# A change to a kernel

A Trainium2 kernel in raw Bass. Each change is traced through the code before it is run; then its result is given, and at the end why.

## The inputs

From the reference program:

~~~python
D_MODEL = 1024
BATCH = 1
SEQ = 256
DEPTH = 1
HEAD_DIM = 64
MIX_WIDTH = D_MODEL
ATT_HEADS = 8
GDN_HEADS = 8
ATT_WIDTH = ATT_HEADS * HEAD_DIM
GDN_WIDTH = GDN_HEADS * HEAD_DIM
MOBA_BLOCK = 256
MOBA_TOPK = 3
MOBA_QCHUNK = 32
GDN_CHUNK = 64
CONV_WIDTH = 4
D_FF = 4 * D_MODEL
REL_BUCKETS = 32
REL_MAX_EXACT = 16
REL_MAX_DIST = 128
EPS = 1e-6
IN_SIZES = [ATT_WIDTH, ATT_WIDTH, ATT_WIDTH, 3 * GDN_WIDTH, GDN_WIDTH, GDN_HEADS, GDN_HEADS]
IN_COLS = sum(IN_SIZES)
CONV_WIDTH_2 = D_MODEL
CONV_K = 3
RET_HEADS = 4
RET_QK_DIM = D_MODEL // RET_HEADS
RET_V_DIM = 2 * RET_QK_DIM
RET_QK = RET_HEADS * RET_QK_DIM
RET_V = RET_HEADS * RET_V_DIM
CHUNK = 128
ROPE_BASE = 10000.0
D_FF_2 = -(-8 * D_MODEL // (3 * 256)) * 256
IN_SIZES_2 = (CONV_WIDTH_2, CONV_WIDTH_2, CONV_WIDTH_2, RET_QK, RET_QK, RET_V, RET_V, D_MODEL, D_MODEL)
N_IN = sum(IN_SIZES_2)
_drawn_inputs = setup_inputs
def setup_inputs(seed=0):
    out = dict(first_inputs(seed))
    for name, value in second_inputs(seed + 1).items():
        if name != "x":
            out[name + "_2"] = value
    return out
def setup_inputs(seed=0):
    import zlib
    import numpy as np
    out = dict(_drawn_inputs(seed))
    spreads = {}
    factors = {'g_ret_2': 6.306, 'g_ffn_2': 3.732}
    for name, (base, spread) in spreads.items():
        noise = np.random.default_rng([zlib.crc32(name.encode()), seed]).standard_normal(out[name].shape)
        drawn = base * np.exp(spread * noise) if base else spread * noise
        out[name] = __import__('jax').numpy.asarray(drawn.astype(out[name].dtype))
    for name, factor in factors.items():
        out[name] = (out[name] * factor).astype(out[name].dtype)
    return out
~~~

## The kernel

This version passes the check below. Parts that the changes do not touch are left out, as marked.

~~~python
import math
from contextlib import ExitStack
import numpy as np
import concourse.bass as bass
from concourse import mybir
F32 = mybir.dt.float32
FR = mybir.dt.float32r
ALU = mybir.AluOpType
ACT = mybir.ActivationFunctionType
AXX = mybir.AxisListType.X
EPS = 1e-6
S = 256
# ... lines 13 to 16 left out
U = 2048
# ... lines 18 to 23 left out
BASE = 8
LEVELS = (8, 16, 32)
# ... lines 26 to 30 left out
def table_gdn():
# ... lines 32 to 38 left out
    for l, s in enumerate(LEVELS):
# ... lines 40 to 112 left out
        self.sem, self.at, self.strict = sem, {}, False
    def begin(self, e):
        self.e, self.n, self.met, self.arrivals = e, 0, {}, {}
    def tick(self, *names):
        self.n += 1
        for name in names:
            self.at[name] = self.n
        return 1
    def mark(self, name):
        self.at[name] = self.n
    def wait_ge(self, by, name):
        value = by.at[name] if self.strict else by.at.get(name, 1)
        if value and self.met.get(by, 0) < value:
            self.met[by] = value
            self.e.wait_ge(by.sem, value)
    def wait_dma(self, sem, value=16):
# ... lines 129 to 138 left out
def rep(a, m):
    return a.unsqueeze(1).broadcast_to([128, m, a.shape[1]])
def cols(c):
    return slice(c * 512, c * 512 + 512)
def heads(a):
    return a.rearrange("p (h n) -> p h n", n=64)
# ... lines 145 to 150 left out
def place(k):
    c = k % 4 // 2 * 128
    return k // 4 * 2 + k % 2, slice(c, c + 128)
# ... lines 154 to 158 left out
def memory(nc, top):
    M = Memory()
    def sb(stack, name, shape, dt=F32):
        return stack.enter_context(nc.sbuf_tensor("t_" + name, shape, dt))
    M.banks = top.enter_context(nc.psum_tensor("banks", [128, 8, 512], F32))
    M.bank = [M.banks[:, i, :] for i in range(8)]
    M.raw = sb(top, "raw", [128, RR, U])
    M.wh = sb(top, "wh", [128, HR, U], FR)
    M.wl = sb(top, "wl", [128, HR, U], FR)
    M.hx = sb(top, "hx", [128, 8, 2, S], FR)
    M.hh, M.hl = M.hx[:, :, 0, :], M.hx[:, :, 1, :]
    M.x = sb(top, "x", [128, 2, D])
    M.xt = sb(top, "xt", [128, 2, D])
    M.ident = sb(top, "ident", [128, 128])
    M.small = sb(top, "small", [128, 256])
    st = M.st = sb(top, "st", [128, 128])
    M.half = sb(top, "half", [128, 128])
    hold = sb(top, "hold", [128, 2048])
    M.wbc = hold[:, 0:1024]
    M.rest = M.wbc.rearrange("p (i n) -> p i n", i=2)
    M.junk, M.junk2 = hold[:, 1024:1536], hold[:, 1536:2048]
    M.ms, M.mp, M.part, M.xpart = st[:, 0:2], st[:, 2:4], st[:, 4:8], st[:, 8:12]
    M.lg, M.sp = st[:, 16:24], st[:, 24:32]
    M.mv, M.rs = st[:, 40:44].rearrange("p (n w) -> p n w", w=2), st[:, 44:46]
    with ExitStack() as p1:
# ... lines 184 to 187 left out
        M.dU = sb(p1, "dU", [128, 16, 128])
        M.AT = hold[:].rearrange("p (s n) -> p s n", n=128)
# ... lines 190 to 193 left out
        M.ng8 = kb[:, 0, 0:384]
        M.X = cin1[:, 0:1024].rearrange("p (s n) -> p s n", s=16)
        M.sq = cin1[:, 0:2048]
        M.zz = cin1[:, 2048:3072].rearrange("p (t n) -> p t n", t=2)
        M.nearby = M.xt[:].rearrange("p t (s n) -> p (t s) n", n=128)
        M.XT = M.xt[:, 0, :].rearrange("p (s n) -> p s n", n=64)
        fold = tab[:, 7:10, :].rearrange("p a n -> p (a n)")
        M.levels = [fold[:, 64 * l:64 * l + 64] for l in range(len(LEVELS))]
        M.same64, M.eye64 = fold[:, 192:256], fold[:, 256:320]
        M.kT = cout1[:, 0:1024].rearrange("p (j s) -> p j s", j=4)
        M.kq = cout1[:, 1024:3072].rearrange("p (j c w n) -> p j c w n", j=4, c=2, w=2)
        M.kd = tm[:, 0, 0:512]
        M.triu, M.nstrict, M.ones, M.near, M.same, delta, M.cap = (tab[:, i, :] for i in range(7))
        M.delta = delta[:, 0:BASE]
        M.oh = cout1[0:32, 0:384]
        M.ng = cout1[0:8, 512:896]
        M.rb = cout1[0:32, 1024:1032]
        M.rrow = cout1[0:8, 1280:1664]
        M.ab = M.dU[:, 0:2, :].rearrange("p a n -> p (a n)")
        M.sa, M.eb = (gs[:, i:i + 16].rearrange("p (c h) -> p c h", c=2) for i in (0, 16))
        M.sa1, M.eb1, M.sn = gs[:, 0:16], gs[:, 16:32], gs[:, 32:48]
        M.ea, M.beta, M.graw, M.gcum = gs[:, 48:56], gs[:, 56:72], gs[:, 72:88], gs[:, 88:104]
        M.eg, M.kdx, M.rn, M.so = gs[:, 104:120], gs[:, 120:136], gs[:, 136:168], gs[:, 176:192]
        M.ab_ = M.ng8[:, 0:128].rearrange("p (s i) -> p s i", i=BASE)
        M.xc = M.ng8[:, 128:256].rearrange("p (s i) -> p s i", i=BASE)
        M.pr = M.ng8[:, 256:384].rearrange("p (s i) -> p s i", i=BASE)
        M.co = M.sq[:, 1024:2048]
        M.Ug = [heads(kb[:, g, :]) for g in range(2)]
        M.zt = cout1[:, 0:1024].rearrange("p (c n) -> p c n", c=2)
        M.vn, M.S1 = tm[:, 1, 0:512], tm[:, 1, 512:768]
        M.o_all = M.sq[:, 0:1024].rearrange("p (c n) -> p c n", c=2)
        M.qs, M.r1 = M.sq[:, 1024:1536], M.sq[:, 1536:2048]
        M.osq = kb[:].rearrange("p c n -> p (c n)")
# ... lines 227 to 237 left out
        M.up = sb(p2, "up", [128, 2, 512])
        M.tail = sb(p2, "tail", [128, 2, 512])
        M.rl = sb(p2, "rl", [128, 2, 512])
        M.sqb = sb(p2, "sqb", [128, 2, 512])
        M.mh = sb(p2, "mh", [128, 6, S], FR)
        M.ml = sb(p2, "ml", [128, 6, S], FR)
    with ExitStack() as p3:
        M.ya = sb(p3, "ya", [128, 2, D])
        M.Dm = sb(p3, "Dm", [128, 4, 512])
        M.vv = sb(p3, "vv", [128, 2, 512])
# ... lines 248 to 258 left out
        M.gt = sb(p3, "gt", [128, 4, S])
        M.rt = sb(p3, "rt", [128, 2, 512])
        M.ry = sb(p3, "ry", [128, 4, S])
        M.rh = sb(p3, "rh", [128, 4, S], FR)
        M.rlo = sb(p3, "rlo", [128, 4, S], FR)
        M.sg = sb(p3, "sg", [128, 2, 2, 512])
        M.gh = sb(p3, "gh", [128, 8, S], FR)
        M.gl_ = sb(p3, "gl_", [128, 8, S], FR)
        M.bn = sb(p3, "bn", [128, 2, 8])
    with ExitStack() as p4:
        M.gl = sb(p4, "gl", [128, 2, 512])
        M.gsum = sb(p4, "gsum", [128, 2, 512])
        M.usum = sb(p4, "usum", [128, 2, 512])
        M.gtail = sb(p4, "gtail", [128, 2, 512])
        M.utail = sb(p4, "utail", [128, 2, 512])
        M.fh = sb(p4, "fh", [128, 4, S], FR)
        M.fl = sb(p4, "fl", [128, 4, S], FR)
    return M
def build(nc, A, out):
    with ExitStack() as top:
        M = memory(nc, top)
        PE, AC, DV, PO = (Line(top.enter_context(nc.semaphore(n + "_done"))) for n in ("pe", "act", "dve", "pool"))
# ... lines 281 to 285 left out
        at = {}
        H, W = (M.hh, M.hl), (M.wh, M.wl)
        bank, st, gs, tab, ident = M.bank, M.st, M.gs, M.tab, M.ident
# ... lines 289 to 293 left out
        def tensor(e):
# ... lines 295 to 297 left out
            def take(tile, b=None):
                if b is None:
                    b = 4 + turn[0] % 4
                    turn[0] += 1
                at[tile] = b
                return b
            def opened(b):
                if free[b]:
                    q.wait_ge(*free[b])
            def drain(b, by, name):
                free[b] = (by, name)
            def next_unit():
                i = unit[0]
                unit[0] += 1
                return i
            def all_of(by, name):
                return lambda k: q.wait_ge(by, name)
            def transpose(o, i):
                q.wait_dma(LD["ident"])
                return e.transpose(o, i, ident[:])
            def b_unit(tile, arrived, by, name, kind="B", k_outer=False, mid=None, halved=False):
                b, i = take(tile), next_unit()
# ... lines 320 to 323 left out
                opened(b)
# ... lines 325 to 345 left out
            def wide_unit(tile, arrived, by, name, mid=None, pair=None):
                if pair is None:
                    turn[0] += turn[0] % 2
                b, i = take(tile, pair), next_unit()
                if pair is None:
                    take((tile, 1))
# ... lines 352 to 354 left out
                opened(b)
                opened(b + 1)
                for k in range(8):
                    arrived(k)
                    for w in range(2):
                        for c in range(2):
                            wk = slice(k * 256 + c * 128, k * 256 + c * 128 + 128)
# ... lines 362 to 373 left out
            def a_unit(kind, name, act, arrived, ks, outs, first, last, hooks={}):
# ... lines 375 to 384 left out
                for n_, (t, kk) in enumerate(order):
                    arrived(ks[kk])
                    if first and t not in met:
                        met.add(t)
                        for b in outs[t]:
                            opened(b)
# ... lines 391 to 422 left out
            def c_block(name, arrived, drains, mid=None, banks=(None, None)):
                outs = [[take((name, t), banks[t])] for t in range(2)]
# ... lines 425 to 430 left out
            def turn_x(g):
                bs = [take(("turn", g, p)) for p in range(4)]
                for b in bs:
                    opened(b)
# ... lines 435 to 445 left out
            def between(g, drains):
# ... lines 447 to 449 left out
                for t in range(2):
                    bs = [take(("turn", g, t, 0), 2 * t), take(("turn", g, t, 1), 2 * t + 1),
                          take(("turn", g, t, 2)), take(("turn", g, t, 3))]
                    for p, b in enumerate(bs):
                        opened(b)
# ... lines 455 to 459 left out
                    bo = take(("first", g, t))
                    opened(bo)
# ... lines 462 to 477 left out
            b = take("bias", 0)
            opened(b)
# ... lines 480 to 485 left out
            def token_major(w):
                for c in range(2):
                    b = take(("tm", w, c), 2 * w + c if w < 2 else None)
                    opened(b)
# ... lines 490 to 497 left out
            for u in range(6):
                b_unit(("conv", u), x_in, AC, ("cin", u), k_outer=u == 0, halved=u == 0,
                       mid=queries_and_keys if u == 5 else None)
                if u == 0:
                    b = take("gates")
                    opened(b)
# ... lines 504 to 507 left out
                elif u == 1:
                    b = take("sums")
                    opened(b)
# ... lines 511 to 515 left out
                elif u == 3:
                    for g in range(4):
                        b = take(("decay", g), g)
                        opened(b)
# ... lines 520 to 527 left out
            for c in range(2):
                for w, (src, name) in enumerate(((M.tm[:, c, 512:1024], ("nk", c)), (M.kb[:, c, :], ("kb", c)),
                                                 (M.tm[:, c, 0:512], ("nq", c)))):
                    b = take(("kT", c, w))
                    opened(b)
                    q.wait_ge(DV, name)
                    for a in range(4):
                        m = transpose(bank[b][:, a * 128:a * 128 + 128], src[:, a * 128:a * 128 + 128])
# ... lines 536 to 538 left out
            def att_scores(p):
                bs = [take(("S", 2 * p + w)) for w in range(2)]
                q.wait_ge(AC, ("qk", 3))
                for b in bs:
                    opened(b)
                for w, b in enumerate(bs):
                    r = slice(64 * w, 64 * w + 64)
                    e.matmul(bank[b][:, 0:128], M.qT[r, p, 0:128], M.kTa[r, p, 0:128], start=True, stop=True)
                for w, b in enumerate(bs):
                    r = slice(64 * w, 64 * w + 64)
                    e.matmul(bank[b][:, 128:384], M.qT[r, p, 128:256], M.kTa[r, p, :], start=True,
                             stop=True).then_inc(q.sem, q.tick(("S", 2 * p + w)))
                    drain(b, DV, ("P", 2 * p + w))
            def att_turn(p):
                for h in (2 * p, 2 * p + 1):
                    b = take(("Pt", h))
                    opened(b)
                    q.wait_ge(DV, ("Pn", h))
                    for i in range(3):
                        m = transpose(bank[b][:, i * 128:i * 128 + 128], M.Ps[h % 4][:, i * 128:i * 128 + 128])
                    m.then_inc(q.sem, q.tick(("Pt", h)))
                    drain(b, AC, ("PT", h))
            def att_out(p):
                b = take(("PV", p), 3)
                opened(b)
                q.wait_ge(AC, ("PT", 2 * p + 1))
                q.wait_ge(AC, ("va", 1))
                for i, (o, n) in enumerate((((0, 256), (0, 256)), ((128, 256), (256, 384)))):
                    for h in (2 * p, 2 * p + 1):
                        p0 = 64 * (h % 2)
                        m = e.matmul(bank[b][p0:p0 + 64, o[0]:o[1]], M.va[:, i, h * 64:h * 64 + 64],
                                     M.PTs[h % 4][:, n[0]:n[1]], start=i == 0, stop=i == 1)
                m.then_inc(q.sem, q.tick(("PV", p)))
                drain(b, DV, ("ol", p))
            for g in range(0, 8, 2):
                bs = [take(("KQ", g + w)) for w in range(2)]
                q.wait_ge(AC, ("kT", 1, 2))
                s0 = 8 * (g // 4) + 4 * (g % 4 // 2)
                for b in bs:
                    opened(b)
                for i in range(2):
                    for w, b in enumerate(bs):
                        c, h = (s0 + w + 2 * i) // 8, (s0 + w + 2 * i) % 8
                        p0 = 64 * w
                        m = e.matmul(bank[b][:, i * 256:i * 256 + 256],
                                     M.kT[p0:p0 + 64, h // 2, c * 128:c * 128 + 128],
                                     M.kq[p0:p0 + 64, h // 2, c, :, :].rearrange("p w n -> p (w n)"),
                                     start=True, stop=True)
                        if i == 1:
                            m.then_inc(q.sem, q.tick(("KQ", g + w)))
                for w, b in enumerate(bs):
                    drain(b, DV, ("dq", g + w))
            b_unit(("qk", 2), x_in, AC, ("qk", 2))
            b_unit(("qk", 3), x_in, AC, ("qk", 3))
            q.wait_ge(DV, "spread")
            for i in range(2):
                opened(i)
                e.matmul(bank[i][:], M.same, M.sq[:, i * 512:i * 512 + 512], start=True,
                         stop=True).then_inc(q.sem, q.tick(("co", i)))
                drain(i, AC, ("co", i))
            att_scores(0)
            c_block("va", x_in, [(AC, ("va", t)) for t in range(2)], banks=(2, 3))
            q.mark("w_in read")
            def blocks(b, i, left, right):
                for a in range(2):
                    p = slice(64 * a, 64 * a + 64)
                    m = e.matmul(bank[b][p, i * 64:i * 64 + 64], left(p), right(p), start=True, stop=True)
# ... lines 606 to 655 stand in the diff
                opened(b)
                for h in range(8):
                    for a in range(2):
                        p = slice(64 * a, 64 * a + 64)
                        m = e.matmul(bank[b][p, h * 64:h * 64 + 64], M.XT[p, 8 * c + h, :],
                                     rhs[p, h * 64:h * 64 + 64], start=h == 0, stop=h == 7, skip_group_check=True)
                m.then_inc(q.sem, q.tick(("v", c)))
            def cross(c):
                b = take(("cross", c))
                opened(b)
                q.wait_ge(AC, ("y1", c))
                for h in range(8):
                    m = e.matmul(bank[b][64:128, h * 64:h * 64 + 64], M.AT[0:64, 8 * c + h, 64:128],
                                 M.vn[0:64, h * 64:h * 64 + 64], start=True, stop=True)
                m.then_inc(q.sem, q.tick(("cross", c)))
                drain(b, DV, ("zt", c))
            def mend(c):
                q.wait_ge(DV, ("zt", c))
                b = solved[c]
                for h in range(8):
                    m = e.matmul(bank[b][64:128, h * 64:h * 64 + 64], M.XT[64:128, 8 * c + h, :],
                                 M.zt[64:128, c, h * 64:h * 64 + 64], start=False, stop=True, skip_group_check=True)
                m.then_inc(q.sem, q.tick(("vm", c)))
                drain(b, AC, ("v", c))
            q.wait_ge(AC, ("X", len(LEVELS), 1))
            q.wait_ge(PO, ("vb", 1))
            solve(0, M.tm[:, 0, 1024:1536])
            att_out(3)
            cross(0)
            q.mark("attention")
            def after_state():
                b = take("s1")
                opened(b)
                q.wait_ge(AC, ("v", 0))
                q.wait_ge(PO, "kd")
                for h in range(8):
                    p0 = 64 * (h % 2)
                    m = e.matmul(bank[b][p0:p0 + 64, (h // 2) * 64:(h // 2) * 64 + 64], M.kd[:, h * 64:h * 64 + 64],
                                 M.vn[:, h * 64:h * 64 + 64], start=True, stop=True)
                m.then_inc(q.sem, q.tick("s1"))
                drain(b, AC, "s1")
                b = take("o0")
                opened(b)
                q.wait_ge(DV, ("dq", 7))
                for h in range(8):
                    m = e.matmul(bank[b][:, h * 64:h * 64 + 64], M.dU[:, h, :], M.vn[:, h * 64:h * 64 + 64],
                                 start=True, stop=True)
                m.then_inc(q.sem, q.tick("o0"))
                drain(b, DV, "oa")
                for which in range(2):
                    bs = [take(("onto", which, w)) for w in range(2)]
                    for b in bs:
                        opened(b)
                    q.wait_ge(AC, "s1")
                    for j in range(4):
                        for w, b in enumerate(bs):
# ... lines 712 to 721 left out
            def turn_y(c):
                b = take(("ty", c))
                opened(b)
# ... lines 725 to 730 left out
            def last_outputs():
                b = take("o1")
                opened(b)
# ... lines 734 to 750 left out
            def turn_up():
                for u in range(2):
                    b = take(("f", u))
                    opened(b)
# ... lines 755 to 780 left out
            def scores(h):
                b = take(("sc", h), h)
                opened(b)
# ... lines 784 to 807 left out
            def turn_merged(cb):
                for p in (2 * cb, 2 * cb + 1):
                    b = take(("mt", p))
                    opened(b)
# ... lines 812 to 821 left out
            for h in range(4):
# ... lines 823 to 827 left out
                bs = [take(("rv", h, n), None if h else n) for n in range(2)]
                for n, b in enumerate(bs):
                    opened(b)
# ... lines 831 to 844 left out
                for u in range(2):
                    b = take(("rtt", h, u))
                    opened(b)
# ... lines 848 to 868 left out
            for tile in ("fg", "fu"):
                turn[0] += turn[0] % 2
                first[tile] = take((tile, 0))
                take((tile, 0, 1))
            def turn_tile(t):
                for p, b in enumerate((0, 1, 2, 3) if t else (0, 1, first["fu"], first["fu"] + 1)):
                    take(("turn", "ffn", t, p), b)
                    opened(b)
# ... lines 877 to 891 left out
            for t in range(2):
                ts_ = slice(t * 128, t * 128 + 128)
                for tile, b, i in pairs:
                    h = i % HR
                    if t == 0:
                        q.wait_ge(AC, ("hi", i))
                        opened(b)
                        opened(b + 1)
                    else:
                        q.wait_ge(DV, ("lo", i))
                    for k in range(8):
                        q.wait_ge(DV, ("xl", "ffn", t, k))
                        for w in range(t + 1):
                            for c in range(2):
                                wk = slice(k * 256 + c * 128, k * 256 + c * 128 + 128)
# ... lines 907 to 929 left out
        def scalar(e):
# ... lines 931 to 933 left out
            def hi(upto):
                while done[0] < min(upto + 1, len(PLAN)):
# ... lines 936 to 938 left out
                    n = 1024 if PLAN[i][0] == "Z" else U
# ... lines 940 to 942 left out
                    e.copy(M.wh[:, h, 0:n], M.raw[:, r, 0:n]).then_inc(q.sem, q.tick(("hi", i)))
            def next_unit():
                hi(unit[0] + AHEAD)
                unit[0] += 1
            def hi_halves():
# ... lines 948 to 952 left out
                for p in range(2):
                    e.copy(M.wh[:, i % HR, p * 1024:p * 1024 + 1024],
# ... lines 955 to 984 left out
            def between(g, w, taken, dst):
# ... lines 986 to 1005 left out
                for t in range(2):
                    q.wait_ge(PE, ("first", g, t))
                    e.copy(dst[:, t, :], bank[at["first", g, t]][:]).then_inc(q.sem, q.tick(taken(t)))
# ... lines 1009 to 1019 left out
            e.copy(M.ab, bank[at["ab"]][:, 0:S]).then_inc(q.sem, q.tick("ab"))
# ... lines 1021 to 1025 left out
            def token_major(w):
                for c in range(2):
                    b = at["tm", w, c]
                    q.wait_ge(PE, ("tm", w, c))
                    e.copy(M.tm[:, c, w * 512:w * 512 + 512], bank[b][:]).then_inc(q.sem, q.tick(("tm", w, c)))
# ... lines 1031 to 1036 left out
            for u in range(6):
# ... lines 1038 to 1042 left out
                e.copy(M.cin[:, 2 * u:2 * u + 2, 3:], halves(bank[at["conv", u]][:])).then_inc(
# ... lines 1044 to 1060 left out
                    e.activation(M.sn, M.sn, ACT.Ln, bias=1.0).then_inc(q.sem, q.tick("sn2"))
                elif u == 1:
                    q.wait_ge(DV, "gc")
                    e.activation(M.eg, M.gcum, ACT.Exp).then_inc(q.sem, q.tick("eg"))
                    q.wait_ge(DV, "kdx0")
                    e.activation(M.kdx, M.kdx, ACT.Exp).then_inc(q.sem, q.tick("kdx"))
                else:
                    if u == 2:
                        silu_of(0)
                    silu_of(u - 1)
                    if u == 5:
                        silu_of(5)
            def qk(u):
                next_unit()
                q.wait_ge(PE, ("qk", u))
                e.activation((M.qT, M.kTa)[u // 2][:, 2 * (u % 2):2 * (u % 2) + 2, :], halves(bank[at["qk", u]][:]),
                             ACT.Copy, scale=(0.125, 1.0)[u // 2]).then_inc(q.sem, q.tick(("qk", u)))
            next_unit()
            token_major(2)
            next_unit()
            for c in range(2):
                q.wait_ge(PE, ("z", c))
                e.activation(M.zz[:, c, :], bank[at["z", c]][:], ACT.Silu).then_inc(q.sem, q.tick(("zz", c)))
            q.wait_ge(DV, ("dU", 3))
            e.activation(M.dU[:], M.dU[:], ACT.Exp).then_inc(q.sem, q.tick("dexp"))
            qk(0)
            for c in range(2):
                for w, dst in enumerate((M.kT[:, :, c * 128:c * 128 + 128], M.kq[:, :, c, 0, :], M.kq[:, :, c, 1, :])):
                    q.wait_ge(PE, ("kT", c, w))
                    e.copy(dst, quarters(bank[at["kT", c, w]][:])).then_inc(q.sem, q.tick(("kT", c, w)))
            qk(1)
            qk(2)
            qk(3)
            def att_exp(h):
                nm, sm = (gs[:, 192 + 4 * (h % 4) + a:194 + 4 * (h % 4) + a] for a in (0, 2))
                q.wait_ge(DV, ("nm", h))
                for i, (lo, hi_) in enumerate(((0, 128), (128, 384))):
                    e.activation(M.Ps[h % 4][:, lo:hi_], M.Ps[h % 4][:, lo:hi_], ACT.Exp, bias=nm[:, i:i + 1],
                                 accum_out=sm[:, i:i + 1]).then_inc(q.sem, q.tick(("exp", h)))
            def att_turn(p):
                for h in (2 * p, 2 * p + 1):
                    q.wait_ge(PE, ("Pt", h))
                    if p >= 2:
                        q.wait_ge(PE, ("PV", p - 2))
                    e.copy(M.PTs[h % 4], bank[at["Pt", h]][:, 0:384]).then_inc(q.sem, q.tick(("PT", h)))
            def att_out(p):
                q.wait_ge(PE, ("PV", p))
                q.wait_ge(PE, "w_in read")
                e.copy(M.hh[:, p, :], bank[3][:, 0:256]).then_inc(q.sem, q.tick(("oh", p)))
            for i in range(2):
                q.wait_ge(PE, ("co", i))
                e.copy(M.co[:, i * 512:i * 512 + 512], bank[i][:]).then_inc(q.sem, q.tick(("co", i)))
            next_unit()
            att_exp(0)
            att_exp(1)
            for c in range(2):
# ... lines 1117 to 1148 stand in the diff
                    q.wait_ge(PE, "o0")
                e.copy(M.vn[0:64, :], bank[at["v", c]][0:64, :]).then_inc(q.sem, q.tick(("y1", c)))
            def second_half(c):
                q.wait_ge(PE, ("vm", c))
                e.copy(M.vn[64:128, :], bank[at["v", c]][64:128, :]).then_inc(q.sem, q.tick(("v", c)))
            first_half(0)
            att_out(3)
            next_unit()
            q.mark("attention")
            second_half(0)
            next_unit()
            q.wait_ge(PE, "s1")
            e.copy(M.S1, bank[at["s1"]][:, 0:256]).then_inc(q.sem, q.tick("s1"))
            def gated_norm(c, name):
                q.wait_ge(DV, name)
                e.activation(M.osq[:, c * 512:c * 512 + 512], M.o_all[:, c, :], ACT.Square,
                             scale=0.125).then_inc(q.sem, q.tick(("osq", c)))
            def turn_y(c):
                q.wait_ge(PE, ("ty", c))
                e.copy(M.hh[:, 4:8, c * 128:c * 128 + 128], quarters(bank[at["ty", c]][:])).then_inc(
                    q.sem, q.tick(("yh", c)))
            gated_norm(0, "oa")
            first_half(1)
            hi(unit[0] + AHEAD)
            second_half(1)
            turn_y(0)
            gated_norm(1, "o1")
            next_unit()
            hi_halves()
            next_unit()
            turn_y(1)
            between("mlp", par("pre_mlp"), lambda t: ("up", t), M.up)
            def tail(i):
                q_ = i % 2
                q.wait_ge(PE, ("f", i))
                if i >= 4:
                    q.wait_ge(DV, ("fs", i - 2))
                e.copy(halves(M.tail[:, q_, :]), both(M.banks, at["f", i], 1)).then_inc(q.sem, q.tick(("tail", i)))
            def leading(i):
                q_, r = i % 2, i % 3
                q.wait_ge(DV, ("sqb", i))
                if i >= 3:
                    q.wait_ge(PE, (("down", i - 3), 1))
                e.copy(M.mh[:, 2 * r:2 * r + 2, :].rearrange("p a s -> p (a s)"), M.sqb[:, q_, :]).then_inc(
                    q.sem, q.tick(("mh", i)))
            for i in range(2, 16):
                next_unit()
                if i == 2:
                    leading(0)
                    leading(1)
                tail(i)
                leading(i)
                next_unit()
                if i == 9:
                    q.wait_ge(DV, "sp0")
                    e.activation(M.sp, M.sp, ACT.Exp).then_inc(q.sem, q.tick("sp1"))
# ... lines 1205 to 1213 left out
            def rest(tile, seen):
# ... lines 1215 to 1219 left out
                e.copy(halves(M.rest[:, s, :]), both(M.banks, at[tile], 1)).then_inc(q.sem, q.tick((tile, "rest")))
            for i in range(4):
# ... lines 1222 to 1228 left out
                e.copy(M.yh[:, 2 * i:2 * i + 2, :], M.cv[:, i % 2]).then_inc(q.sem, q.tick(("cyh", i)))
                q.wait_ge(DV, ("D1", i))
                e.activation(M.Dm[:, i, :], M.Dm[:, i, :], ACT.Exp).then_inc(q.sem, q.tick(("D", i)))
            for h in range(4):
                next_unit()
                rest(("rot", h, 0), ("turned", h - 1, 0) if h else ("gcs", 3))
                next_unit()
                rest(("rot", h, 1), ("turned", h - 1, 1) if h else ("gbs", 3))
                if h == 0:
                    for k in range(4):
                        next_unit()
                    for t in range(2):
                        for c in range(2):
                            q.wait_ge(PE, (("wa", 3), t))
                            e.copy(M.ya[:, t, cols(c)], bank[2 * t + c][:]).then_inc(q.sem, q.tick(("ya", t, c)))
# ... lines 1244 to 1259 left out
            for h in range(4):
                if h:
                    next_unit()
                    next_unit()
                    for t in range(2):
                        q.wait_ge(PE, (("vv", h), t))
                        q.wait_ge(PE, ("rv", h - 1, 1))
                        e.copy(M.vv[:, t, :], bank[at[("vv", h), t]][:]).then_inc(q.sem, q.tick(("vv", h, t)))
                for u in range(2):
                    if h:
                        next_unit()
                    rest(("g", h, u), ("gsm", h - 1, u) if h else ("turned", 3, u))
# ... lines 1272 to 1280 left out
                for u in range(2):
# ... lines 1282 to 1284 left out
                    e.copy(M.rh[:, 2 * u:2 * u + 2, :], M.ry[:, 2 * u:2 * u + 2, :]).then_inc(
# ... lines 1286 to 1290 left out
            for t in range(2):
                q.wait_ge(PE, (("wr", 4, 1), t))
                q.wait_ge(PE, ("rtt", 3, 1))
                e.copy(M.rt[:, t, :], bank[2 * t + 1][:]).then_inc(q.sem, q.tick(("yr1", t)))
            def turn_merged(cb):
                for p in (2 * cb, 2 * cb + 1):
                    q.wait_ge(PE, ("mt", p))
                    e.copy(M.gh[:, 2 * p:2 * p + 2, :], halves(bank[at["mt", p]][:])).then_inc(
# ... lines 1299 to 1318 left out
            for i in range(11):
# ... lines 1320 to 1324 left out
                e.copy(halves(M.gtail[:, q_, :]), both(M.banks, at["fg", i], 1)).then_inc(q.sem, q.tick(("gtail", i)))
# ... lines 1326 to 1329 left out
                e.copy(halves(M.utail[:, q_, :]), both(M.banks, at["fu", i], 1)).then_inc(q.sem, q.tick(("utail", i)))
# ... lines 1331 to 1333 left out
                e.copy(M.fh[:, 2 * q_:2 * q_ + 2, :].rearrange("p a s -> p (a s)"), M.gl[:, q_, :]).then_inc(
# ... lines 1335 to 1346 left out
        def vector(e):
# ... lines 1348 to 1350 left out
            def lo(upto):
                while done[0] < min(upto + 1, len(PLAN)):
# ... lines 1353 to 1355 left out
                    n = 1024 if PLAN[i][0] == "Z" else U
# ... lines 1357 to 1360 left out
            def next_unit():
                lo(unit[0] + AHEAD)
                unit[0] += 1
            def lo_half(p):
# ... lines 1365 to 1368 left out
                a = slice(p * 1024, p * 1024 + 1024)
                e.tensor_tensor(M.wl[:, i % HR, a], M.raw[:, i % RR, a], M.wh[:, i % HR, a].bitcast(F32),
                                ALU.subtract).then_inc(q.sem, q.tick(("lo", i, p), *[("lo", i)] * p))
            def tt(o, a, b, op, *names):
                return e.tensor_tensor(o, a, b, op).then_inc(q.sem, q.tick(*names))
# ... lines 1374 to 1460 left out
            for u in range(6):
                next_unit()
                if u == 5:
# ... lines 1464 to 1466 left out
                    e.tensor_reduce(M.rn, heads(M.sq), AXX, ALU.add).then_inc(q.sem, q.tick("rn0"))
# ... lines 1468 to 1476 left out
                if u == 0:
                    q.wait_ge(PE, "gates")
                    pv = halves(bank[at["gates"]][:, 0:256])
                    tt(M.sa, pv[:, :, 112:120], rep(par("dt_bias"), 2), ALU.add, "sa")
# ... lines 1481 to 1491 left out
                    stt(M.graw.rearrange("p (c h) -> p c h", c=2), M.sn.rearrange("p (c h) -> p c h", c=2), -1.0,
                        rep(M.ea, 2), ALU.mult, ALU.mult, "graw")
# ... lines 1494 to 1509 left out
            for c in range(2):
                q.wait_ge(AC, ("tm", 1, c))
                tt(heads(M.tm[:, c, 512:1024]), heads(M.tm[:, c, 512:1024]), bc(rk[:, c, :], 64), ALU.mult, ("nk", c))
                q.wait_ge(q, ("nk", c))
                tt(heads(M.kb[:, c, :]), heads(M.tm[:, c, 512:1024]), bc(M.beta[:, 8 * c:8 * c + 8], 64), ALU.mult,
                   ("kb", c))
            next_unit()
            for c in range(2):
                tt(heads(M.tm[:, c, 0:512]), heads(M.tm[:, c, 0:512]), bc(rq[:, c, :], 64), ALU.mult, ("nq", c))
            q.wait_ge(AC, "dexp")
            tt(M.AT, M.dU[:], rep(M.nstrict, 16), ALU.mult, "dS")
            next_unit()
            next_unit()
            def att_scores(h):
                nm = gs[:, 192 + 4 * (h % 4):194 + 4 * (h % 4)]
                parts = ((0, 128), (128, 384))
                P = M.Ps[h % 4]
                q.wait_ge(PE, ("S", h))
                if h >= 4:
                    q.wait_ge(PE, ("Pt", h - 4))
                q.wait_dma(LD[f"T{h}"], 32)
                tt(P, bank[at["S", h]][:, 0:384], M.Ts[h % 4], ALU.add, ("P", h))
                q.wait_ge(q, ("P", h))
                for i, (l, r) in enumerate(parts):
                    e.tensor_reduce(nm[:, i:i + 1], P[:, l:r], AXX, ALU.max).then_inc(q.sem, q.tick(("nm0", h)))
                q.wait_ge(q, ("nm0", h))
                ts(nm, nm, -1.0, None, ALU.mult, None, ("nm", h))
            def att_norm(h):
                sm = gs[:, 194 + 4 * (h % 4):196 + 4 * (h % 4)]
                q.wait_ge(AC, ("exp", h))
                e.reciprocal(sm, sm).then_inc(q.sem, q.tick(("sm", h)))
                q.wait_ge(q, ("sm", h))
                for i, (l, r) in enumerate(((0, 128), (128, 384))):
                    ts(M.Ps[h % 4][:, l:r], M.Ps[h % 4][:, l:r], sm[:, i:i + 1], None, ALU.mult, None, ("Pn", h))
            def att_out(p):
                q.wait_ge(AC, ("oh", p))
                tt(M.hl[:, p, :], bank[3][:, 0:256], M.hh[:, p, :].bitcast(F32), ALU.subtract, ("ol", p))
            for g in range(8):
                s0 = 8 * (g // 4) + 4 * (g % 4 // 2) + g % 2
                v = bank[at["KQ", g]][:].rearrange("p (i w n) -> p i w n", i=2, w=2)
                a_, du = M.AT[:, s0:s0 + 3:2, :], M.dU[:, s0:s0 + 3:2, :]
                q.wait_ge(PE, ("KQ", g))
                q.wait_ge(q, "dS")
                tt(a_, v[:, :, 0, :], a_, ALU.mult, ("AT", g))
                tt(du, v[:, :, 1, :], du, ALU.mult, ("dq", g))
            next_unit()
            q.wait_ge(q, ("AT", 7))
            tt(M.nearby, M.AT, rep(M.near, 16), ALU.mult, "near")
            q.wait_ge(q, "near")
            blocks = M.nearby.rearrange("p s (b i) -> p s b i", i=BASE)
            for n in (8, 4, 2):
                tt(blocks[:, :, 0:n, :], blocks[:, :, 0:n, :], blocks[:, :, n:2 * n, :], ALU.add, ("fold", n))
                q.wait_ge(q, ("fold", n))
            tt(M.ab_, blocks[:, :, 0, :], blocks[:, :, 1, :], ALU.add, "ab_")
            q.wait_ge(q, "ab_")
            tt(M.sq[:, 0:1024].rearrange("p (n j) -> p n j", j=BASE), bc(M.ng8[:, 0:128], BASE), rep(M.delta, 128),
               ALU.mult, "spread")
            next_unit()
            tt(M.AT, M.AT, rep(ident[:], 16), ALU.add, "A")
            att_scores(0)
            att_scores(1)
            next_unit()
            att_norm(0)
            att_norm(1)
            co4 = M.co.rearrange("p (s i j) -> p s i j", i=BASE, j=BASE)
            q.wait_ge(AC, ("co", 1))
            e.tensor_copy(M.xc, rep(M.delta, 16)).then_inc(q.sem, q.tick(("xc0", 0)))
            for j in range(BASE - 1):
                n = BASE - 1 - j
                q.wait_ge(q, ("xc0", j))
                tt(M.pr[:, :, 0:n], co4[:, :, j + 1:, j], M.xc[:, :, j:j + 1].broadcast_to([128, 16, n]), ALU.mult,
                   ("pr", j))
                q.wait_ge(q, ("pr", j))
                tt(M.xc[:, :, j + 1:], M.xc[:, :, j + 1:], M.pr[:, :, 0:n], ALU.add, ("xc0", j + 1))
            q.wait_ge(q, ("xc0", BASE - 1))
            tt(M.XT.rearrange("p s (b i) -> p s b i", i=BASE),
# ... lines 1586 to 1607 stand in the diff
            att_out(3)
            to_second_half(0)
            next_unit()
            q.mark("attention")
            q.wait_ge(PE, "o0")
            e.tensor_copy(M.o_all[:, 0, :], bank[at["o0"]][:]).then_inc(q.sem, q.tick("oa"))
            eg1 = M.eg[:, 8:16].rearrange("p (j w) -> p j w", w=2)
            for which, dst in enumerate((M.r1, M.qs)):
                for w in range(2):
                    q.wait_ge(PE, ("onto", which, w))
                    tt(heads(dst).rearrange("p (j w) n -> p j w n", w=2)[:, :, w, :],
                       heads(bank[at["onto", which, w]][:, 0:256]), bc(eg1[:, :, w], 64), ALU.mult, ("onto", which, w))
                if which == 0:
                    q.wait_ge(q, ("onto", 0, 1))
                    q.wait_ge(PO, ("vb", 1))
                    tt(M.r1, M.tm[:, 1, 1024:1536], M.r1, ALU.subtract, "r1")
            next_unit()
            def gated_norm(c):
                o, so = M.o_all[:, c, :], M.so[:, c * 8:c * 8 + 8]
                q.wait_ge(AC, ("osq", c))
                e.tensor_reduce(so, heads(M.osq[:, c * 512:c * 512 + 512]), AXX, ALU.add).then_inc(
                    q.sem, q.tick(("so0", c)))
                q.wait_ge(q, ("so0", c))
                ts(so, so, EPS, None, ALU.add, None, ("so1", c))
                if c:
                    lo_half(0)
                q.wait_ge(PO, ("so", c))
                tt(heads(o), heads(o), bc(so, 64), ALU.mult, ("on", c))
                q.wait_ge(q, ("on", c))
                q.wait_ge(PO, ("zw", 1))
                tt(o, o, M.zz[:, c, :], ALU.mult, ("y", c))
            def turn_y(c):
                ts_ = slice(c * 128, c * 128 + 128)
                q.wait_ge(AC, ("yh", c))
                tt(M.hl[:, 4:8, ts_], quarters(bank[at["ty", c]][:]), M.hh[:, 4:8, ts_].bitcast(F32), ALU.subtract,
                   ("yl", c))
            gated_norm(0)
            to_second_half(1)
            lo(unit[0] + AHEAD)
            turn_y(0)
            q.wait_ge(PE, "o1")
            q.wait_ge(q, ("onto", 1, 1))
            tt(M.o_all[:, 1, :], bank[at["o1"]][:], M.qs, ALU.add, "o1")
            next_unit()
            gated_norm(1)
            lo_half(1)
            next_unit()
            turn_y(1)
            between("mlp", par("pre_mlp"), LD["post_mix"])
            q.mark("mlp")
            def square(i):
                q_, r = i % 2, i % 3
                rl = halves(M.rl[:, q_, :])
                q.wait_ge(PE, ("f", i))
                if i < 2:
                    e.tensor_copy(M.rl[:, q_, :], bank[at["f", i]]).then_inc(q.sem, q.tick(("fs", i)))
# ... lines 1664 to 1743 left out
            def rotate(h, w):
# ... lines 1745 to 1753 left out
                tt(halves(M.ra[:, w, 0, :]), v, rep(M.rope[:, 0, :], 2), ALU.mult, ("ra", h, w))
                tt(halves(M.ra[:, w, 1, :]), v, rep(M.rope[:, 1, :], 2), ALU.mult, ("rb", h, w), ("turned", h, w))
# ... lines 1756 to 1903 left out
        def gpsimd(e):
            q = PO
            q.begin(e)
            def tt(o, a, b, op, *names):
                return e.tensor_tensor(o, a, b, op).then_inc(q.sem, q.tick(*names))
# ... lines 1909 to 1914 left out
            def load_T(h):
                skew, dst = A["skew"], M.Ts[h % 4]
# ... lines 1917 to 1919 left out
                e.dma_start(dst[:, 128:384], bass.AP(skew.tensor, h * 128 * 384 + 127,
                                                     [[383, 128], [1, 256]])).then_inc(LD[f"T{h}"], 16)
                e.dma_start(dst[:, 0:128], bass.AP(skew.tensor, h * 128 * 384 + 255,
# ... lines 1923 to 1939 left out
            for c in range(2):
                o = heads(M.tm[:, c, 1024:1536])
# ... lines 1942 to 1944 left out
            for c in range(2):
                z = heads(M.zz[:, c, :])
                q.wait_ge(AC, ("zz", c))
                q.wait_dma(LD["small"])
                tt(z, z, rep(par("gdn_w"), 8), ALU.mult, ("zw", c))
            q.wait_ge(AC, ("kT", 1, 2))
            q.wait_ge(AC, "kdx")
            tt(heads(M.kd), heads(M.tm[:, 0, 512:1024]), bc(M.kdx[:, 0:8], 64), ALU.mult, "kd")
# ... lines 1953 to 1975 left out
            for h in range(4):
                for w, dst in enumerate((M.qr, M.kr)):
                    va, vb = halves(M.ra[:, w, 0, :]), halves(M.ra[:, w, 1, :])
                    q.wait_ge(DV, ("rb", h, w))
                    tt(dst[:, 2 * h, :], va[:, 0], vb[:, 1], ALU.subtract, ("rot0", h, w))
                    tt(dst[:, 2 * h + 1, :], va[:, 1], vb[:, 0], ALU.add, ("rot", h, w))
# ... lines 1982 to 2000 left out
        def sync(e):
# ... lines 2002 to 2004 left out
            def weights(i):
# ... lines 2006 to 2008 left out
                n = 1024 if PLAN[i][0] == "Z" else U
# ... lines 2010 to 2015 left out
            for t in range(2):
                for by, a in ((AC, slice(0, 384)), (DV, slice(384, 1024))):
# ... lines 2018 to 2030 left out
def kernel(**inputs):
# ... lines 2032 to 2034 left out
    W = np.empty((len(PLAN), 128, U), np.float32)
    for i, u in enumerate(PLAN):
        w = g[u[1]][0]
        if u[0] == "B":
            W[i] = w[:, u[2]:u[2] + 256].reshape(8, 128, 256).transpose(1, 0, 2).reshape(128, U)
# ... lines 2040 to 2042 left out
        elif u[0] == "C":
            W[i] = w[128 * u[3]:128 * u[3] + 512, u[2]:u[2] + 512].reshape(4, 128, 512).transpose(1, 0, 2).reshape(128, U)
        else:
            W[i] = w[128 * u[2]:128 * u[2] + 256, :].reshape(2, 128, 1024).transpose(1, 0, 2).reshape(128, U)
# ... lines 2047 to 2067 left out
    A = {n: nc.dram_tensor("in_" + n, a.shape, F32, kind="ExternalInput").ap() for n, a in arrays.items()}
    A["skew"] = nc.dram_tensor("skew", [8, 128, 384], F32, kind="Internal").ap()
    A["scr"] = nc.dram_tensor("scr", [8, 384], F32, kind="Internal").ap()
# ... lines 2071 to 2074 left out
~~~

## The check

Each version is built for the chip and then run in the instruction-level simulator with its race detector on. The run must end, and the outputs must be finite and agree with the reference within bounds. A version can fail by a data race, a semaphore race, a deadlock, NaN or inf, wrong values, a read of memory that it has not written, or a refusal by the build. The simulator fills memory that was never written with NaN and refuses most reads of bytes that still belong to an earlier tile.

## Change 1, to the kernel above

~~~diff
--- before.py
+++ after.py
@@ -606,50 +606,41 @@
                 return m
             att_turn(0)
             att_scores(1)
-            for g in range(2):
-                b = take(("Xt", g), g)
-                opened(b)
-                q.wait_ge(DV, "XT")
-                for i in range(8):
-                    m = blocks(b, i, lambda p: M.XT[p, 8 * g + i, :], lambda p: M.eye64[p, :])
-                m.then_inc(q.sem, q.tick(("Xt", g)))
-                drain(b, AC, ("X", 0, g))
             att_out(0)
             for l in range(len(LEVELS)):
+                by_turn = DV if l == 1 else AC
                 for g in range(2):
                     b = take(("U", l, g), (2 * l + g) % 3)
                     opened(b)
-                    q.wait_ge(AC, ("X", l, g))
+                    q.wait_ge(AC if l else DV, ("X", l, g))
                     q.wait_ge(DV, "A")
                     for i in range(8):
                         m = blocks(b, i, lambda p: M.AT[p, 8 * g + i, p], lambda p: M.X[p, 8 * g + i, :])
                     m.then_inc(q.sem, q.tick(("U", l, g)))
                     drain(b, DV, ("Ug", l, g))
-                    if l:
+                    if l == 2:
                         b = take(("Xi", l, g))
                         opened(b)
                         for i in range(8):
                             m = blocks(b, i, lambda p: M.X[p, 8 * g + i, :], lambda p: M.eye64[p, :])
                         m.then_inc(q.sem, q.tick(("Xi", l, g)))
                         drain(b, AC, ("XT", l, g))
-                if l < 2:
-                    att_turn(l + 1)
-                    att_scores(l + 2)
+                if l:
+                    att_out(l)
                 for g in range(2):
                     b = take(("R", l, g))
                     opened(b)
                     q.wait_ge(DV, ("Ug", l, g))
                     if l:
-                        q.wait_ge(AC, ("XT", l, g))
+                        q.wait_ge(by_turn, ("XT", l, g))
                     for i in range(8):
                         u, x = lambda p: M.Ug[g][p, i, :], lambda p: M.XT[p, 8 * g + i, :]
                         m = blocks(b, i, u, x) if l == len(LEVELS) - 1 else blocks(b, i, x, u)
                     m.then_inc(q.sem, q.tick(("R", l, g)))
                     drain(b, AC, ("X", l + 1, g))
+                att_turn(l + 1)
                 if l < 2:
-                    att_out(l + 1)
-                else:
-                    att_turn(3)
+                    att_scores(l + 2)
             solved = [None, None]
             def solve(c, rhs):
                 b = solved[c] = take(("v", c))
@@ -1117,32 +1108,28 @@
                 q.wait_ge(PE, ("va", c))
                 e.copy(M.va[:, c, :], bank[at["va", c]][:]).then_inc(q.sem, q.tick(("va", c)))
             att_turn(0)
-            for g in range(2):
-                q.wait_ge(PE, ("Xt", g))
-                e.copy(M.X[:, 8 * g:8 * g + 8, :], heads(bank[at["Xt", g]][:])).then_inc(q.sem, q.tick(("X", 0, g)))
-                att_exp(2 + g)
+            att_exp(2)
             att_out(0)
+            att_exp(3)
             for l in range(len(LEVELS)):
-                if l:
+                if l == 2:
                     for g in range(2):
                         q.wait_ge(PE, ("Xi", l, g))
                         e.copy(M.XT[:, 8 * g:8 * g + 8, :], heads(bank[at["Xi", l, g]][:])).then_inc(
                             q.sem, q.tick(("XT", l, g)))
-                        if (l, g) == (1, 0):
-                            next_unit()
-                if l < 2:
-                    att_turn(l + 1)
+                if l:
+                    att_out(l)
                 dst = M.XT if l == len(LEVELS) - 1 else M.X
                 for g in range(2):
                     q.wait_ge(PE, ("R", l, g))
                     e.copy(dst[:, 8 * g:8 * g + 8, :], heads(bank[at["R", l, g]][:])).then_inc(
                         q.sem, q.tick(("X", l + 1, g)))
-                    if l < 2:
-                        att_exp(2 * l + 4 + g)
+                att_turn(l + 1)
                 if l < 2:
-                    att_out(l + 1)
-                else:
-                    att_turn(3)
+                    att_exp(2 * l + 4)
+                    att_exp(2 * l + 5)
+                if l == 1:
+                    next_unit()
             def first_half(c):
                 q.wait_ge(PE, ("v", c))
                 if c:
@@ -1586,22 +1573,37 @@
                M.xc.unsqueeze(2).broadcast_to([128, 16, 8, BASE]),
                M.same64.rearrange("p (b i) -> p b i", i=BASE).unsqueeze(1).broadcast_to([128, 16, 8, BASE]),
                ALU.mult, "XT")
+            def turned(dst, src, g, name):
+                a = slice(8 * g, 8 * g + 8)
+                e.transpose(dst[:, a, :].rearrange("p s n -> p (s n)"),
+                            src[:, a, :].rearrange("p s n -> p (s n)")).then_inc(q.sem, q.tick(name))
+            def masked(l, g):
+                q.wait_ge(PE, ("U", l, g))
+                tt(M.Ug[g], heads(bank[at["U", l, g]][:]), rep(M.levels[l], 8), ALU.mult, ("Ug", l, g))
+            q.wait_ge(q, "XT")
+            for g in range(2):
+                turned(M.X, M.XT, g, ("X", 0, g))
             att_scores(2)
+            masked(0, 0)
             att_scores(3)
+            masked(0, 1)
             att_norm(2)
             att_norm(3)
-            for l in range(len(LEVELS)):
-                for g in range(2):
-                    q.wait_ge(PE, ("U", l, g))
-                    tt(M.Ug[g], heads(bank[at["U", l, g]][:]), rep(M.levels[l], 8), ALU.mult, ("Ug", l, g))
+            att_out(0)
+            for l in (1, 2):
+                att_scores(2 * l + 2)
+                if l == 1:
+                    for g in range(2):
+                        q.wait_ge(AC, ("X", 1, g))
+                        turned(M.XT, M.X, g, ("XT", 1, g))
+                att_scores(2 * l + 3)
+                masked(l, 0)
+                att_norm(2 * l + 2)
+                masked(l, 1)
+                att_norm(2 * l + 3)
                 att_out(l)
                 if l == 1:
                     next_unit()
-                if l < 2:
-                    for h in (2 * l + 4, 2 * l + 5):
-                        att_scores(h)
-                    for h in (2 * l + 4, 2 * l + 5):
-                        att_norm(h)
             def to_second_half(c):
                 q.wait_ge(PE, ("cross", c))
                 e.tensor_copy(M.zt[64:128, c, :], bank[at["cross", c]][64:128, :]).then_inc(q.sem, q.tick(("zt", c)))
~~~

### Trace

1. Hunks in order.
 - PE: the `("Xt", g)` matmul turn (banks 0, 1) goes. `U(0,g)` now waits `DV ("X", 0, g)`. `Xi` stays for l = 2 only. `att_out(l)` moves between U and R for l ≥ 1. `R(1,g)` waits `by_turn` = DV. `att_turn(l + 1)` and `att_scores(l + 2)` follow R.
 - ACT: the copies to `M.X` at level 0 and the level-1 `XT` copies go. `att_exp` and `att_out` are reordered. `next_unit()` moves from between the two `Xi(1)` copies to the end of l = 1, behind `att_exp(6)` and `att_exp(7)`.
 - DVE: `turned` (a vector transpose) writes `M.X` at level 0 and `M.XT` at level 1. `masked` replaces the inner loop. Scores, masks and norms interleave; `next_unit()` stays after `att_out(1)`.

2. Values of `turned`. The Trainium skill's VectorE page says the vector transpose works in separate 32×32 blocks, while `M.X[p, s, :]` holds 64×64 tiles. Does that lose off-diagonal blocks? At level 0, `same64` with `BASE` 8 makes `M.XT` diagonal in 8×8 blocks. After `LEVELS[0]` = 8 the blocks of `X(1)` are 16 wide. Both lie inside 32×32 diagonal blocks, and zero blocks transpose to zero. At l = 2 the blocks are 32 wide and the matmul turn remains. The operands are fp32 SBUF views of 128 × 512, and both start at partition 0. The values hold.

3. Aliases. `M.X` is `cin1[:, 0:1024]`, the same bytes as `M.sq[:, 0:1024]`, which PE reads for `("co", i)`. DVE executed `q.wait_ge(AC, ("co", 1))` before building `xc`, and ACT's copy waits for PE's `("co", 1)`, so the readers are finished. `M.co` is the upper half and is untouched. `q.wait_ge(q, "XT")` precedes the first `turned`.

4. `M.XT` rewritten at level 1 while PE may read it? `turned(M.XT, M.X, g, ...)` waits `AC ("X", 1, g)`, and that copy waits `PE ("R", 0, g)`, the last reader of those slots. ACT's later write of `M.X` waits `R(1,g)`, which waits `DV ("XT", 1, g)`; thus the transpose has read its source. Closed.

5. Rotating banks, with r the bank of S0: Pt0, Pt1 = r+2, r+3; S2, S3 = r, r+1; R00, R01 = r+2, r+3; Pt2, Pt3 = r, r+1; S4, S5 = r+2, r+3; R10, R11 = r, r+1; Pt4, Pt5 = r+2, r+3; S6, S7 = r, r+1; Xi20, Xi21 = r+2, r+3; R20, R21 = r, r+1; Pt6, Pt7 = r+2, r+3; v0 = r. Each has a drain before reuse: S4 waits `AC ("X", 1, 0)`, R10 waits PT2, S6 waits `X(2,0)`, Xi20 waits PT4, R20 waits P6. U uses banks 0, 1, 2, 0, 1, 2; U(1,0) on bank 2 waits `AC ("va", 0)`. Two takes are gone, so the parity that `wide_unit` adjusts is unchanged.

6. Progress, first level. DVE: X0, scores(2), masked(0,0), scores(3), masked(0,1), norm(2), norm(3), out(0). ACT: PT0, PT1, exp(2), oh0, exp(3), X(1,0), X(1,1). PE: Pt0, Pt1, S2, S3, PV0, U, R. `exp(3)` needs nm3, which needs U(0,0); PE reaches that without ACT beyond PT1. No cycle.

7. Level 1. DVE: scores(4), XT(1), scores(5), masked(1,0), norm(4), masked(1,1), norm(5), out(1), `next_unit()`, then scores(6). ACT: PT2, PT3, exp(4), exp(5), oh1, X(2,0), X(2,1), PT4, PT5, exp(6), exp(7), `next_unit()`. Up to out(1) every wait is met. Then `att_exp(6)` needs `q.wait_ge(DV, ("nm", 6))`, and nm6 comes from `att_scores(6)`, behind DVE's `next_unit()`. What does that call need?

8. DVE's `next_unit` runs `lo(unit[0] + AHEAD)`. The low part is `raw - wh`, as `lo_half` shows, and `wh` is written by ACT's `hi`, which ticks `("hi", i)`. So `lo(i)` must follow `hi(i)`; the wait itself stands in left-out lines. Both sides use the same formula, so the n-th calls match. Are the two level-1 calls the same ordinal?

9. Count forward. ACT: 1 before the u loop and 6 in it if it has one each (lines left out), 2 around `token_major(2)`, 4 in `qk`, 1 before `att_exp(0)`, so the level call is the 15th. This agrees with 1 unit for `ab`, 6 conv units, 4 qk units and two units each for z and va. DVE prints 6 + 1 + 2 + 1 + 1 + 1 = 12, which would make its level call the 13th, two behind; lines 1374 to 1460 and 1494 to 1509 are left out and may hold the missing ones.

10. That disagreement is resolved from the other end. After the level call ACT has `next_unit` after `att_out(3)`, another after `second_half(0)`, `hi(unit[0] + AHEAD)`, one `next_unit`, `hi_halves()`, one `next_unit`. DVE has one after `att_out(3)`, one after "r1", `lo(unit[0] + AHEAD)`, one after "o1", `lo_half(0)` and `lo_half(1)`, one more. The sequences pair off call for call, and `hi_halves` and the `lo_half` calls handle one unit in halves, so they must name the same i. With equal counts after the level call, the counts at it are equal too.

11. So the cycle is: DVE `lo(i)` waits for ACT `hi(i)`; ACT's `hi(i)` is queued behind `att_exp(6)`, which waits for nm6; nm6 is queued behind DVE's `lo(i)`. The queues issue in order, as the skill's TensorE page states strict FIFO for ACT and DVE. Before the change, ACT's call stood between the `Xi(1)` copies, ahead of `att_exp(6)`, so it depended only on PE.

12. Remaining places. `gs` slots: nm6 reuses h % 4 = 2 after norm(2). `Ps` reuse waits `PE ("Pt", h - 4)`, and `PTs` reuse waits `PV`. Level 2 and the solve keep their old waits.

13. Forecast: data, banks and transposes look ordered and right. The moved ACT `next_unit()` closes a two-engine cycle that holds on every schedule, so a deadlock at the end of level 1 is expected. The residual doubt is the left-out `lo` lines and the hidden unit count.

Verdict before the run: it deadlocks (chance of passing: 14 in 100).

### Result

The version deadlocked.

~~~text
DeadlockException: Deadlock detected!
simulate(): machine quiescent with 18 timeline(s) still parked — deadlock:
  Core 0: DVE waits for ACT, ACT waits for DVE.
  Core 0: DVE is stuck at I-1891 (TensorTensor, kernel.py:1346): act_done (Sem101) is 111 and must be >= 116. ACT I-709 (Activation, kernel.py:1089) would add 1, but ACT is stuck at it; 387 more instructions w
~~~

## Trying a fix

Step 11 names this cycle. DVE's stuck TensorTensor is in `lo`; ACT's Activation is in `att_exp`. From 111, `att_exp(6)` and `att_exp(7)` tick 112 to 115, and the `hi` copy behind them is likely the awaited 116. Moving ACT's call ahead breaks the cycle.

~~~diff
--- before.py
+++ after.py
@@ -1125,10 +1125,10 @@
                     e.copy(dst[:, 8 * g:8 * g + 8, :], heads(bank[at["R", l, g]][:])).then_inc(
                         q.sem, q.tick(("X", l + 1, g)))
+                if l == 1:
+                    next_unit()
                 att_turn(l + 1)
                 if l < 2:
                     att_exp(2 * l + 4)
                     att_exp(2 * l + 5)
-                if l == 1:
-                    next_unit()
             def first_half(c):
                 q.wait_ge(PE, ("v", c))
~~~

ACT now reaches `hi` after the `X(2, g)` copies, whose waits need only DVE work up to `masked(1, 1)`, ahead of DVE's `next_unit()`. `lo` can then finish and `att_scores(6)` can supply `nm6`. The number of calls stays the same. The main risk is a value or ordering fault in level 2 or the solve that the deadlock hid; the printed waits show none. Chance of passing: 88 in 100.

The patched version passed the check.

The run confirms that moving ACT's `next_unit()` ahead of `att_exp(6)` ends the deadlock; the patched version was not run on a chip. The waits inside `hi` stand in left-out lines, so only the run shows that they are met at the new place. This cures the fault and adds no wait. It gives up the change's placement of the call behind heads 6 and 7 and keeps the rest. A slot between `att_turn(l + 1)` and `att_exp(2 * l + 4)` would also break the printed cycle. The hunks passed together, so no single one is proven alone.

## Why change 1 failed

The deciding rule comes from the code, with the in-order ACT and DVE queues stated on the Trainium skill's TensorE page: a refill call that another engine's matching call waits for must not stand behind a wait whose producer is queued behind that matching call. Before the change, ACT's call had heads 4 and 5 ahead of it, whose maxima DVE makes before its own level-1 call. A chip would be harmed too: the semaphore waits are real, so the run would hang.

The trace in hindsight. The forecast was right, by the right cause. Steps 7, 10 and 11 decided it.

Step 11 is false where it says of the old ACT call that "it depended only on PE". ACT's `att_exp(4)` and `att_exp(5)` stood ahead of it and wait for `("nm", 4)` and `("nm", 5)` from DVE.

Steps 8, 9 and 10 rested on left-out lines: the wait in `lo`, and the units that would make DVE's 12 printed calls equal to ACT's 14 before the level call. The message bears both out, since the awaited count is the first tick after heads 6 and 7. The patched version's pass leaves steps 2 to 5 unchallenged in the simulator.

To carry over. When a change reorders a staged refill on one engine, pair its n-th call with the consumer engine's n-th call, and list the waits that now stand ahead of the producer's call; one of them whose own producer is queued behind the consumer's call closes a cycle.
